# A change to a kernel

A Trainium2 kernel in raw Bass. Each change is traced through the code before it is run; then its result is given, and at the end why.

## The inputs

From the reference program:

~~~python
D_MODEL = 1024
BATCH = 1
SEQ = 256
DEPTH = 1
DEC_BATCH = 1
DEC_SEQ = 64
PAST_LEN = 128
CHUNK = 64
A_HEADS = 8
A_DK = 128
A_DV = 128
D_A = A_HEADS * A_DK
D_B = D_MODEL // 2
CONV_K = 31
N_EXPERTS = 16
N_GROUPS = 4
EXP_PER_GROUP = N_EXPERTS // N_GROUPS
TOP_K = 2
D_FF = D_MODEL
MASK_SCORE = -1.0e4
N_IN = 4 * D_A + 2 * D_B + 2 * D_MODEL
SPLITS = [D_A, 2 * D_A, 3 * D_A, 4 * D_A, 4 * D_A + D_B, 4 * D_A + 2 * D_B,
          4 * D_A + 2 * D_B + D_MODEL]
DN_ALPHA = (2 * DEPTH) ** 0.25
DN_BETA = (8 * DEPTH) ** -0.25
LN_EPS = 1e-5
kernel_name = "hgrn2_conformer_gated_moe_stream_step"
_drawn_inputs = setup_inputs
def setup_inputs(seed: int = 0) -> dict:
    key = jax.random.key(seed)
    ks = jax.random.split(key, 32)
    n = lambda i, s: jax.random.normal(ks[i], s, jnp.float32)
    return {
        "x_prompt": n(0, (BATCH, SEQ, D_MODEL)),
        "x_sample": n(1, (DEC_BATCH, DEC_SEQ, D_MODEL)),
        "state_hgrn": 0.3 * n(2, (DEPTH, DEC_BATCH, A_HEADS, A_DK, A_DV)),
        "state_conv": 0.5 * n(3, (DEPTH, DEC_BATCH, CONV_K - 1, D_B)),
        "ln_in_g": 1.0 + 0.05 * n(4, (D_MODEL,)),
        "ln_in_b": 0.05 * n(5, (D_MODEL,)),
        "w_in": n(6, (DEPTH, D_MODEL, N_IN)) * D_MODEL ** -0.5,
        "lb_logits": 0.5 * n(7, (DEPTH, D_A)),
        "hg_norm_g": 1.0 + 0.05 * n(8, (DEPTH, A_DV)),
        "w_o_a": n(9, (DEPTH, D_A, D_MODEL)) * (D_A ** -0.5 * DN_BETA),
        "conv_w": n(10, (DEPTH, CONV_K, D_B)) * CONV_K ** -0.5,
        "conv_b": 0.02 * n(11, (DEPTH, D_B)),
        "cn_g": 1.0 + 0.05 * n(12, (DEPTH, D_B)),
        "cn_b": 0.05 * n(13, (DEPTH, D_B)),
        "w_o_b": n(14, (DEPTH, D_B, D_MODEL)) * (D_B ** -0.5 * DN_BETA),
        "w_out": n(15, (DEPTH, D_MODEL, D_MODEL)) * (D_MODEL ** -0.5 * DN_BETA),
        "ln1_g": 1.0 + 0.05 * n(16, (DEPTH, D_MODEL)),
        "ln1_b": 0.05 * n(17, (DEPTH, D_MODEL)),
        "w_router": n(18, (D_MODEL, N_EXPERTS)) * D_MODEL ** -0.5,
        "router_bias": 0.01 * n(19, (N_EXPERTS,)),
        "w_gate_e": n(20, (DEPTH, N_EXPERTS, D_MODEL, D_FF)) * D_MODEL ** -0.5,
        "w_up_e": n(21, (DEPTH, N_EXPERTS, D_MODEL, D_FF)) * D_MODEL ** -0.5,
        "w_down_e": n(22, (DEPTH, N_EXPERTS, D_FF, D_MODEL)) * (D_FF ** -0.5 * DN_BETA),
        "ln2_g": 1.0 + 0.05 * n(23, (DEPTH, D_MODEL)),
        "ln2_b": 0.05 * n(24, (DEPTH, D_MODEL)),
    }
def setup_inputs(seed=0):
    import zlib
    import numpy as np
    out = dict(_drawn_inputs(seed))
    spreads = {}
    factors = {'state_hgrn': 6.875, 'hg_norm_g': 4.051, 'conv_b': 4.279, 'cn_g': 4.054, 'cn_b': 3.331}
    for name, (base, spread) in spreads.items():
        noise = np.random.default_rng([zlib.crc32(name.encode()), seed]).standard_normal(out[name].shape)
        drawn = base * np.exp(spread * noise) if base else spread * noise
        out[name] = __import__('jax').numpy.asarray(drawn.astype(out[name].dtype))
    for name, factor in factors.items():
        out[name] = (out[name] * factor).astype(out[name].dtype)
    return out
~~~

## The kernel

This version passes the check below. Parts that the changes do not touch are left out, as marked.

~~~python
from contextlib import ExitStack
import concourse.bass as bass
from concourse import mybir
F32 = mybir.dt.float32
F32R = mybir.dt.float32r
BF16 = mybir.dt.bfloat16
I32 = mybir.dt.int32
ALU = mybir.AluOpType
ACT = mybir.ActivationFunctionType
AX_X = mybir.AxisListType.X
P = 128
D = 1024
KT = D // P
SEQ, DEC = 256, 64
T = SEQ + DEC
HEADS = 8
DB = 512
CT = DB // P
TAPS = 31
HALO = TAPS - 1
UW = HALO + SEQ + HALO + DEC
CW = UW - HALO
NE = 16
GR = 4
CAP = 64
PAIRS = NE // 2
ROUNDS = T // CAP
RING = 4
# ... lines 29 to 36 left out
COFF = {"ident": 0, "reset": 128, "tri": 128 + T, "i64": 256 + T, "i16": 320 + T, "i4": 336 + T}
CWID = 340 + T
Q0, F0, V0, G0, UA0, UB0, GA0, GB0 = 0, D, 2 * D, 3 * D, 4 * D, 4 * D + DB, 5 * D, 6 * D
def shape_constants():
# ... lines 41 to 46 left out
    c[:, COFF["tri"]:COFF["tri"] + P] = np.triu(np.ones((P, P)), 1)
    c[:, COFF["i64"]:COFF["i64"] + CAP] = np.arange(CAP)
    c[:, COFF["i16"]:COFF["i16"] + NE] = np.arange(NE)
# ... lines 50 to 56 left out
LOGIT_BANKS = [6, 7, 4]
# ... lines 58 to 72 left out
def build(nc, a, o):
    with ExitStack() as ctx:
# ... lines 75 to 85 left out
        ones_t = sb("ones", [P, P])
        ones = ones_t[:, :]
# ... lines 88 to 104 left out
        ps = ctx.enter_context(nc.psum_tensor("ps", [P, 8, 512], F32))
# ... lines 106 to 114 left out
        tri = cst[:, COFF["tri"]:COFF["tri"] + P]
        i64 = cst[:, COFF["i64"]:COFF["i64"] + CAP]
        i16 = cst[:, COFF["i16"]:COFF["i16"] + NE]
# ... lines 118 to 130 left out
        X = [ring[:, 0, b].rearrange("p k n -> p (k n)")[:, 0:XW] for b in range(2)]
# ... lines 132 to 145 left out
        b2, yaccf, wrt, rb, L16, S16, Z16, M16, N16, O1, O2, GT16, PS6, G3, G4, rt, cur, cnt, cnti, eXT0, ehs, eh, ehT, eos, ePm, eGm, eGT = carve(
            0, D, 3 * D, KT * NE, NE, *[48] * 8, 72, 24, 24, 144, 18, 20, 4, KT * P, D, D, KT * P, D, 384, 384, 384)
# ... lines 148 to 156 left out
        rt = rt.rearrange("p (w t n) -> p w t n", w=3, t=3)
# ... lines 158 to 186 left out
        logit_done, route_step, lmax_ready, lexp_ready, chosen, pos_done, routed = (
            sem(n) for n in ("logit_done", "route_step", "lmax_ready", "lexp_ready", "chosen", "pos_done", "routed"))
# ... lines 189 to 222 left out
        def bcast(v, n):
            return v.rearrange("(o n) -> o n", o=1).to_broadcast([P, n])
        @block.sync
        def _(sp):
# ... lines 227 to 303 left out
            sp.dma_start(rb, bcast(a["router_bias"], NE)).then_inc(rb_in, 16)
# ... lines 305 to 323 left out
        def _(pe):
            def mm(out, lhsT, rhs, start, stop):
                return pe.matmul(out, lhsT, rhs, start=start, stop=stop)
# ... lines 327 to 333 left out
            def to_features(src, ready, done, copied, banks, first=0, end=3):
                for t in range(first, end):
                    n = TILES[t][1]
                    pe.wait_ge(ready, t + 1)
                    for hf in range(2):
# ... lines 339 to 341 left out
                        for k in range(4):
                            last = pe.transpose(ps[:, bank, k * P:k * P + n], src[0:n, t, (4 * hf + k) * P:(4 * hf + k + 1) * P], ident[0:n, 0:n])
                        last.then_inc(done, 1)
            to_features(x0, x0_ready, x0T_done, x0T_sb, X0_BANKS)
            def project(bank, hi, lo):
                for k in range(KT):
                    for j, (w, x) in enumerate(((hi, xhk), (lo, xhk), (hi, xlk))):
                        last = mm(ps[:, bank, 0:T], w[:, k * P:k * P + P], x[:, k, :], k == 0 and j == 0, k == KT - 1 and j == 2)
                return last
# ... lines 351 to 369 left out
            def cur_v(i, b, first):
# ... lines 371 to 373 left out
                for t, (t0, n) in enumerate(TILES):
                    for k in range(KT):
                        last = mm(ps[0:n, 3, t * P:t * P + P], xT[:, k, t0:t0 + n], sh[:, b, 3, k, :], k == 0, k == KT - 1)
                last.then_inc(h["v_done"], 1)
            def levels(i, b, t, first):
# ... lines 379 to 384 left out
                for lv in range(8):
# ... lines 386 to 393 left out
                    last = mm(ps[0:n, 4 + lv // 4, (lv % 4) * P:(lv % 4) * P + n], lo, ro, True, True)
                last.then_inc(h["a_done"], 1)
            def prev_kT(i, b, first):
# ... lines 397 to 399 left out
                for t, (t0, n) in enumerate(TILES):
                    last = pe.transpose(ps[0:n, 7, t * P:t * P + P], hkde[:, t0:t0 + n], ident)
                last.then_inc(h["kT_done"], 1)
            def prev_states(i, b):
# ... lines 404 to 406 left out
                for t, (t0, n) in enumerate(TILES):
                    last = mm(ps[:, 7, t * P:t * P + P], hkT[0:n, t, :], hV[0:n, t, :], True, True)
                last.then_inc(h["s_done"], 1)
            def prev_out(i, b, first):
# ... lines 411 to 417 left out
                mm(ps[:, 6, 0:128], hV[:, 0, :], hAS[:, 0, :], True, True)
                mm(ps[:, 6, 128:256], hSA, hqeb[:, 128:256], True, False)
                mm(ps[:, 6, 128:256], hV[:, 1, :], hAS[:, 1, :], False, True)
                mm(ps[:, 6, 256:320], hSst[:, b, :], hqeb[:, 256:320], True, False)
                pe.wait_ge(h["as_ready"], 3 * n1 + 3)
                mm(ps[:, 6, 256:320], hV[0:64, 2, :], hAS[0:64, 2, 0:64], False, True).then_inc(h["o_done"], 1)
            def rms(i, b):
# ... lines 425 to 427 left out
                mm(ps[:, 2, 0:T], ones, hosq, True, True).then_inc(h["rms_done"], 1)
# ... lines 429 to 466 left out
            pe.wait_ge(h["rstd_ready"], 7)
            pe.wait_ge(h["sg_ready"], 8)
            pe.wait_ge(h["v_sb"], 8)
            conv_value(0)
            prev_out(3, 1, False)
            conv_gate(0)
            pe.wait_ge(h["osq_ready"], 8)
            pe.wait_ge(h["am_ready"], 24)
            mm(ps[:, 4, 0:T], ones, hosq, True, True).then_inc(h["rms_done"], 1)
            conv_value(1)
            conv_gate(1)
            pe.wait_ge(h["so_ready"], 8)
            conv_value(2)
            conv_gate(2)
            pe.wait_ge(u_ready, 1)
            conv_value(3)
            conv_gate(3)
            pe.wait_ge(h["o_out"], 9)
            def tail(i, b, first):
                if not first:
                    pe.wait_ge(m_ready, 2 * i + b - 1)
                for s in range(2):
                    pe.wait_ge(tlo_ready, 4 * i + 2 * b + s + 1)
                    project(3 * b + s, t_hi[1 - b][s][1], t_lo[1 - b][s][1])
                pe.wait_ge(wt_in[b], i * 16 + 16)
                for k in range(KT):
                    last = mm(ps[:, 3 * b + 2, 0:T], stl[:, b, 16 + k, :], oT[:, k, :], k == 0, k == KT - 1)
                last.then_inc(t_done, 1)
            pe.wait_ge(u_ready, 4)
            tail(0, 0, True)
            tail(0, 1, True)
            with pe.Fori(1, 3) as i:
                tail(i, 0, False)
                tail(i, 1, False)
            pe.wait_ge(conv_done, 4)
            for c in range(CT):
                last = mm(ps[:, 6, 0:CW], ones, cT[:, c, :], c == 0, c == CT - 1)
            last.then_inc(cmean_done, 1)
            tail(3, 0, False)
            pe.wait_ge(csq_ready, 1)
            for c in range(CT):
                last = mm(ps[:, 7, 0:CW], ones, csq[:, c, :], c == 0, c == CT - 1)
            last.then_inc(cvar_done, 1)
            tail(3, 1, False)
            pe.wait_ge(crs_ready, 1)
            for s in range(2):
                for c in range(CT):
                    last = pe.transpose(ps[0:HALO, 6 + s, c * P:c * P + P], utail[:, c, s, :], ident)
            last.then_inc(tailT_done, 1)
            pe.wait_ge(m_ready, 7)
            pe.wait_ge(cn_ready, 8)
            pe.wait_ge(wb_in, 64)
            for d in range(KT):
                if d == 2:
                    pe.wait_ge(m_ready, 8)
                if d >= 4:
                    pe.wait_ge(mb_ready, d - 3)
                for k in range(CT):
                    last = mm(ps[:, (1, 2, 4, 5)[d % 4], 0:T], sob[k][:, d * P:d * P + P], cn[:, k, :], k == 0, k == CT - 1)
                last.then_inc(yb_done, 1)
            pe.wait_ge(mb_ready, 8)
            pe.wait_ge(wo_in, 16)
            for t, (t0, n) in enumerate(TILES):
                for k in range(KT):
                    for hf in range(2):
                        last = mm(ps[0:n, 2 * t + hf, :], mT[:, k, t0:t0 + n], so[:, k, hf * 512:hf * 512 + 512], k == 0, k == KT - 1)
                    if k == 0:
                        for kk in range(KT):
                            mm(ps[0:n, 2 * t + kk // 4, (kk % 4) * P:(kk % 4) * P + P], xT[:, kk, t0:t0 + n], alI, False, False)
                last.then_inc(mix_done, 1)
            def logits(t):
                t0, n = TILES[t]
                pe.wait_ge(x1T_sb, 2 * t + 2)
                for k in range(KT):
                    last = mm(ps[0:n, LOGIT_BANKS[t], 0:NE], x1T[:, k, t0:t0 + n], wrt[:, k, :], k == 0, k == KT - 1)
                last.then_inc(logit_done, 1)
            pe.wait_ge(wrt_in, 16)
            to_features(x1, x1_ready, x1T_done, x1T_sb, X1_BANKS, 0, 2)
            logits(0)
            to_features(x1, x1_ready, x1T_done, x1T_sb, X1_BANKS, 2, 3)
# ... lines 547 to 555 stand in the diff
            def both(bank, lhs, g):
                for kk in range(4):
                    k = 4 * (g % 2) + kk
                    for hf in range(2):
                        for m in range(2):
                            last = mm(ps[64 * m:64 * m + 64, bank + hf, :], lhs[:, k, 64 * m:64 * m + 64], ring[:, g % RING, m, kk, hf * 512:hf * 512 + 512],
                                      k == 0, k == KT - 1)
                return last
            def group(g, i):
                pe.wait_ge(group_in[g % RING], 32 * (12 // RING) * i + 32 * (g // RING) + 32)
            def gather(n, b, y_used):
                pe.wait_ge(e["pick_ready"], n + 1)
                if y_used is not None:
                    pe.wait_ge(e["y_added"], y_used)
                for k in range(KT):
                    for t in range(3):
                        last = mm(ps[:, 4 + k // 4, (k % 4) * P:(k % 4) * P + P], x1[:, t, k * P:k * P + P], ePm[:, t, :], t == 0, t == 2)
                last.then_inc(e["eXT_done"], 1)
            def gate(n, i, b):
                pe.wait_ge(e["eXT_a"], n + 1)
                pe.wait_ge(e["eXT_b"], n + 1)
                for g in range(6 * b, 6 * b + 2):
                    group(g, i)
                    both(0, eXT[b], g).then_inc(e["group_used"], 1)
            def up(i, b):
                for g in range(6 * b + 2, 6 * b + 4):
                    group(g, i)
                    both(2, eXT[b], g).then_inc(e["group_used"], 1)
            def hidden_T(n):
                pe.wait_ge(e["eh_ready"], n + 1)
                for k in range(KT):
                    last = pe.transpose(ps[:, k // 4, (k % 4) * P:(k % 4) * P + P], eh[:, k * P:k * P + P], ident)
                last.then_inc(e["ehT_done"], 1)
                pe.wait_ge(e["gpick_ready"], n + 1)
                for t, (_, c) in enumerate(TILES):
                    last = pe.transpose(ps[:, 2, t * P:t * P + c], eGm[0:c, t, :], ident[0:c, 0:c])
                last.then_inc(e["eGT_done"], 1)
            def down(n, i, b):
                pe.wait_ge(e["ehT_a"], n + 1)
                pe.wait_ge(e["ehT_b"], n + 1)
                for g in range(6 * b + 4, 6 * b + 6):
                    group(g, i)
                    both(6, ehT, g).then_inc(e["group_used"], 1)
            def scatter(n):
                pe.wait_ge(e["eos_ready"], n + 1)
                pe.wait_ge(e["eGT_sb"], n + 1)
                for t, (_, c) in enumerate(TILES):
                    for hf in range(2):
                        j = 2 * t + hf
                        if j >= 2:
                            pe.wait_ge(e["y_added"], 6 * n + j - 1)
                        mm(ps[0:c, 4 + j % 2, :], eGT[:, t, 0:c], eos[:, hf * 512:hf * 512 + 512], True, True).then_inc(e["y_done"], 1)
            def expert_pair(i, b, begin=False, end=False):
                n = 2 * i + b
                gate(n, i, b)
                if not begin:
                    scatter(n - 1)
                up(i, b)
                if not end:
                    gather(n + 1, 1 - b, None if begin else 6 * n)
                hidden_T(n)
                down(n, i, b)
            gather(0, 0, None)
            expert_pair(0, 0, begin=True)
            expert_pair(0, 1)
            with pe.Fori(1, PAIRS // 2 - 1) as i:
                expert_pair(i, 0)
                expert_pair(i, 1)
            expert_pair(PAIRS // 2 - 1, 0)
            expert_pair(PAIRS // 2 - 1, 1, end=True)
            scatter(PAIRS - 1)
            def late_pair(i, b):
                n = 2 * i + b
                gather(n, b, 6 * n)
                gate(n, i, b)
                up(i, b)
                hidden_T(n)
                down(n, i, b)
                scatter(n)
            more = pe.value_load(flag[0:1, :], min_val=0, max_val=1)
            with pe.If(more != 0):
                with pe.Fori(1, ROUNDS) as r:
# ... lines 638 to 641 left out
        def _(act):
# ... lines 643 to 731 left out
            def tile_exp(i, b, first):
# ... lines 733 to 737 left out
                for t, (t0, c) in enumerate(TILES):
                    last = act.activation(hkde[:, t0:t0 + c], hb[:, t0:t0 + c], ACT.Exp, scale=-1.0, bias=hb[:, t0 + c - 1:t0 + c])
                    signal(act, last, h["kde_ready"], 3 * n + t + 1)
# ... lines 741 to 916 left out
        def _(pool):
            cc = Chain(pool, h["hc_pool"], 12)
            pc = Chain(pool, h["hp_pool"], 6)
            def key_decay(i, b):
# ... lines 921 to 923 left out
                for lv, hs in enumerate(LV):
# ... lines 925 to 927 left out
                    ins = pool.tensor_tensor(xv, bv[:, :, hs - 1:hs].to_broadcast([P, w // (2 * hs), hs]), bv[:, :, 0:hs], ALU.subtract)
# ... lines 929 to 995 left out
        def _(dve):
# ... lines 997 to 1000 left out
            step(dve.memset(ones, 1.0))
# ... lines 1002 to 1055 left out
            def level_decay(i, b):
                n = 2 * i + b
                for lv, hs in enumerate(LV):
# ... lines 1059 to 1061 left out
                    ins = dve.tensor_tensor(xv[:, :, hs:2 * hs], bv[:, :, hs:2 * hs], bv[:, :, hs - 1:hs].to_broadcast([P, w // (2 * hs), hs]), ALU.subtract)
# ... lines 1063 to 1200 left out
            tail(3, 0)
            dve.wait_ge(crs_ready, 1)
            for c in range(CT):
                ins = dve.tensor_tensor(cT[:, c, :], cT[:, c, :], crs, ALU.mult)
                if c < CT - 1:
                    step(ins)
            signal(dve, ins, cz_ready, 1)
            tail(3, 1)
            step(dve.tensor_scalar(alI, ident, ALPHA, None, ALU.mult))
            bc = Chain(dve, mb_step)
            for d in range(KT):
                dve.wait_ge(yb_done, d + 1)
                bc(dve.tensor_tensor(t12[:, d % 2, :], ps[:, (1, 2, 4, 5)[d % 4], 0:T], sgb[:, d, :], ALU.mult))
                signal(dve, dve.tensor_tensor(mT[:, d, :], mT[:, d, :], t12[:, d % 2, :], ALU.add), mb_ready, d + 1)
            def stats1(t, n):
                dve.wait_ge(mix_done, t + 1)
                norm_stats([ps[0:n, 2 * t, :], ps[0:n, 2 * t + 1, :]], t, n, step)
                signal(dve, dve.bn_aggr(mv[0:n, t, :], stats[0:n, t, :, :].rearrange("p s n -> p (s n)")), var1, t + 1)
            def apply1(t, n):
                norm_apply(x1[0:n, t, :], ps[0:n, 2 * t:2 * t + 2, :].rearrange("p b n -> p (b n)"), t, n, gb1[0:n, 0, :], gb1[0:n, 1, :], rstd1, x1_ready, step)
            step(dve.memset(x1[DEC:P, 2, :], 0.0))
            dve.wait_ge(gb1_in, 32)
            stats1(0, 128)
            apply1(0, 128)
            stats1(1, 128)
            apply1(1, 128)
            stats1(2, 64)
            apply1(2, 64)
            rs = Chain(dve, route_step)
            rs(dve.memset(L16, 0.0))
            for t, (_, n) in enumerate(TILES):
                dve.wait_ge(logit_done, t + 1)
                rs(dve.tensor_copy(L16[0:n, t, :], ps[0:n, LOGIT_BANKS[t], 0:NE]))
            mx = cnt[:, 0:3]
            w3 = [P, 3, NE]
            def b3(v):
                return v.rearrange("p (t o) -> p t o", o=1).to_broadcast(w3)
            def bi(v):
                return v.rearrange("p (o n) -> p o n", o=1).to_broadcast(w3)
            rs(dve.tensor_reduce(mx, L16, AX_X, ALU.max))
            signal(dve, dve.tensor_tensor(L16, L16, b3(mx), ALU.subtract), lmax_ready, 1)
            dve.wait_ge(lexp_ready, 1)
            rs(dve.tensor_reduce(mx, L16, AX_X, ALU.add))
            rs(dve.reciprocal(mx, mx))
            rs(dve.tensor_tensor(S16, L16, b3(mx), ALU.mult))
            dve.wait_ge(rb_in, 16)
            rs(dve.tensor_tensor(Z16, S16, bi(rb), ALU.add))
            zg = Z16.rearrange("p t (g s) -> p (t g) s", g=GR)
            rs(dve.tensor_tensor(PS6[:, :, 0:3], zg[:, :, 0:3], zg[:, :, 1:4], ALU.add))
            rs(dve.tensor_tensor(PS6[:, :, 3:5], zg[:, :, 0:2], zg[:, :, 2:4], ALU.add))
            rs(dve.tensor_tensor(PS6[:, :, 5:6], zg[:, :, 0:1], zg[:, :, 3:4], ALU.add))
            gsc, gone = G3[:, 0:3, :], G3[:, 3:6, :]
            rs(dve.tensor_reduce(gsc.rearrange("p t g -> p (t g)"), PS6, AX_X, ALU.max))
            def first_best(score, one, idx, n, work):
                wide = [P, 3, n]
                bb = lambda v: v.rearrange("p (t o) -> p t o", o=1).to_broadcast(wide)
                ib = idx.rearrange("p (o n) -> p o n", o=1).to_broadcast(wide)
                rs(dve.tensor_reduce(mx, score, AX_X, ALU.max))
                rs(dve.tensor_tensor(one, score, bb(mx), ALU.is_equal))
                rs(dve.scalar_tensor_tensor(work, one, -1.0e3, ib, ALU.mult, ALU.add))
                rs(dve.tensor_reduce(mx, work, AX_X, ALU.min))
                rs(dve.tensor_tensor(one, work, bb(mx), ALU.is_equal))
            first_best(gsc, gone, i4, GR, G4[:, 0:3, :])
            def by_group(v):
                return v.rearrange("p t (g o) -> p (t g) o", o=1).to_broadcast([P, 3 * GR, NE // GR])
            mg = M16.rearrange("p t (g s) -> p (t g) s", g=GR)
            rs(dve.tensor_tensor(mg, zg, by_group(gone), ALU.mult))
            rs(dve.tensor_scalar(G4[:, 0:3, :], gone, -MASK_SCORE, MASK_SCORE, ALU.mult, ALU.add))
            rs(dve.tensor_tensor(mg, mg, by_group(G4[:, 0:3, :]), ALU.add))
            first_best(M16, O1, i16, NE, N16)
            rs(dve.scalar_tensor_tensor(M16, O1, -1.0e9, M16, ALU.mult, ALU.add))
            first_best(M16, O2, i16, NE, N16)
            rs(dve.tensor_tensor(rt[:, 1], O1, O2, ALU.add))
            signal(dve, dve.memset(rt[64:128, 1, 2, :], 0.0), chosen, 1)
            rs(dve.tensor_tensor(O1, O1, O2, ALU.add))
            rs(dve.tensor_tensor(GT16, O1, S16, ALU.mult))
            rs(dve.tensor_reduce(mx, GT16, AX_X, ALU.add))
            rs(dve.reciprocal(mx, mx))
            rs(dve.tensor_tensor(rt[:, 2], GT16, b3(mx), ALU.mult))
            rs(dve.memset(rt[64:128, 2, 2, :], 0.0))
# ... lines 1281 to 1286 stand in the diff
            pk = Chain(dve, e["pick_step"], 6)
            gk = Chain(dve, e["gpick_step"], 5)
            def picks(n, p):
                pk.turn(n)
                pk(dve.tensor_copy(cur, rt[:, :, :, bass.ds(2 * p, 2)]))
                for t in range(3):
                    for m in range(2):
                        ins = dve.tensor_scalar(ePm[:, t, 64 * m:64 * m + 64], i64, cur[:, 0, t, m:m + 1], cur[:, 1, t, m:m + 1], ALU.is_equal, ALU.mult)
                        if (t, m) != (2, 1):
                            pk(ins)
                signal(dve, ins, e["pick_ready"], n + 1)
                pk.end()
            def gate_picks(n, used=None):
                gk.turn(n)
                if used is not None:
                    dve.wait_ge(e["eGT_done"], used)
                for t in range(3):
                    for m in range(2):
                        ins = dve.tensor_scalar(eGm[:, t, 64 * m:64 * m + 64], i64, cur[:, 0, t, m:m + 1], cur[:, 2, t, m:m + 1], ALU.is_equal, ALU.mult)
                        if (t, m) != (2, 1):
                            gk(ins)
                signal(dve, ins, e["gpick_ready"], n + 1)
                gk.end()
            def gather_copy(n, b):
                dve.wait_ge(e["eXT_done"], n + 1)
                signal(dve, dve.tensor_copy(eXT[b][:, 4:8, :], ps[:, 5, :].rearrange("p (k n) -> p k n", k=4)), e["eXT_b"], n + 1)
            def hidden(n):
                dve.wait_ge(e["group_used"], 6 * n + 4)
                dve.wait_ge(e["silu_ready"], n + 1)
                signal(dve, dve.tensor_tensor(eh, ehs, ps[:, 2:4, :].rearrange("p b n -> p (b n)"), ALU.mult), e["eh_ready"], n + 1)
            def hidden_copy(n):
                dve.wait_ge(e["ehT_done"], n + 1)
                signal(dve, dve.tensor_copy(ehT[:, 4:8, :], ps[:, 1, :].rearrange("p (k n) -> p k n", k=4)), e["ehT_b"], n + 1)
            def add_outputs(n):
                for t, (_, c) in enumerate(TILES):
                    for hf in range(2):
                        j = 2 * t + hf
                        dve.wait_ge(e["y_done"], 6 * n + j + 1)
                        yv = yacc[0:c, t, hf * 512:hf * 512 + 512]
                        signal(dve, dve.tensor_tensor(yv, yv, ps[0:c, 4 + j % 2, :], ALU.add), e["y_added"], 6 * n + j + 1)
            def expert_pair(i, b, begin=False, end=False):
                n = 2 * i + b
                if not begin:
                    add_outputs(n - 1)
                gate_picks(n, None if begin else n)
                if not end:
                    picks(n + 1, n + 1)
                hidden(n)
                if not end:
                    gather_copy(n + 1, 1 - b)
                hidden_copy(n)
            def late_pair(i, r, b):
                n = 2 * (PAIRS // 2 * r + i) + b
                picks(n, 2 * i + b)
                gather_copy(n, b)
                gate_picks(n)
                hidden(n)
                hidden_copy(n)
                add_outputs(n)
            dve.wait_ge(yacc_ready, 3)
            dve.wait_ge(tail_stored, 32)
            picks(0, 0)
            count()
            gather_copy(0, 0)
            expert_pair(0, 0, begin=True)
            expert_pair(0, 1)
            with dve.Fori(1, PAIRS // 2 - 1) as i:
                expert_pair(i, 0)
                expert_pair(i, 1)
            expert_pair(PAIRS // 2 - 1, 0)
            expert_pair(PAIRS // 2 - 1, 1, end=True)
            add_outputs(PAIRS - 1)
            more = dve.value_load(flag[0:1, :], min_val=0, max_val=1)
            with dve.If(more != 0):
                with dve.Fori(1, ROUNDS) as r:
                    dve.tensor_scalar(rt[:, 0], rt[:, 0], float(-CAP), None, ALU.add).then_inc(h["round"], 1)
                    with dve.Fori(0, PAIRS // 2) as i:
                        dve.wait_ge(h["round"], r)
                        late_pair(i, r, 0)
                        late_pair(i, r, 1)
            ns = Chain(dve, norm_step)
# ... lines 1368 to 1384 left out
def kernel(**inputs):
# ... lines 1386 to 1396 left out
    for n in ("w_gate_e", "w_up_e", "w_down_e"):
        given[n] = _np.ascontiguousarray(given[n][0].reshape(2 * NE, 4, P, D).transpose(0, 2, 1, 3)).reshape(2 * NE, P, 4 * D)
# ... lines 1399 to 1406 left out
~~~

## The check

Each version is built for the chip and then run in the instruction-level simulator with its race detector on. The run must end, and the outputs must be finite and agree with the reference within bounds. A version can fail by a data race, a semaphore race, a deadlock, NaN or inf, wrong values, a read of memory that it has not written, or a refusal by the build. The simulator fills memory that was never written with NaN and refuses most reads of bytes that still belong to an earlier tile.

## Change 1, to the kernel above

~~~diff
--- before.py
+++ after.py
@@ -547,9 +547,9 @@
             logits(1)
             logits(2)
             pe.wait_ge(chosen, 1)
-            for t in range(3):
-                for s in range(t + 1):
-                    last = mm(ps[:, 0, t * NE:t * NE + NE], tri if s == t else ones, rt[:, 1, s, :], s == 0, s == t)
+            mm(ps[:, 0, 0:3 * NE], tri, rt[:, 1].rearrange("p t n -> p (t n)"), True, False)
+            mm(ps[:, 0, NE:3 * NE], ones, rt[:, 1, 0:1, :].to_broadcast([P, 2, NE]), False, False)
+            mm(ps[:, 0, 2 * NE:3 * NE], ones, rt[:, 1, 1, :], False, True).then_inc(pos_done, 1)
             for s in range(3):
                 last = mm(ps[:, 0, 3 * NE:4 * NE], ones, rt[:, 1, s, :], s == 0, s == 2)
             last.then_inc(pos_done, 1)
@@ -1281,6 +1281,7 @@
             dve.wait_ge(pos_done, 1)
             rs(dve.tensor_copy(rt[:, 0], ps[:, 0, 0:3 * NE].rearrange("p (t n) -> p t n", t=3)))
             def count():
+                dve.wait_ge(pos_done, 2)
                 rs(dve.tensor_reduce(cnt[:, 4:5], ps[:, 0, 3 * NE:4 * NE], AX_X, ALU.max))
                 rs(dve.tensor_scalar(cnt[:, 5:6], cnt[:, 4:5], float(CAP), None, ALU.is_gt))
                 signal(dve, dve.tensor_copy(flag, cnt[:, 5:6]), routed, 1)
~~~

### Trace

1. The diff, hunk by hunk.
- Hunk 1 (TensorE): six position matmuls into `ps[:, 0, 0:48]` become three, over columns 0:48, 16:48 and 32:48, with moving operands from `rt[:, 1]`. The third now increments `pos_done`. The count matmuls into `ps[:, 0, 48:64]` are unchanged and give a second increment.
- Hunk 2 (VectorE): `count()` gains `dve.wait_ge(pos_done, 2)` before it reads `ps[:, 0, 48:64]`.

2. Shapes. `rt` has 144 columns with w=3, t=3, so n = 16 and `rt[:, 1]` is columns 48:96. Merging `(t n)` gives one contiguous run of 48, matching output 0:48. The second matmul streams 2×16 = 32 columns into 16:48, and the third streams 16 into 32:48. Every output lies inside bank 0, under 512 columns. Operands are in SBUF and outputs in PSUM. The broadcast has step 0 on a later dim and stays inside the partition. The Trainium skill does not say whether TensorE accepts a step-0 moving operand, so no finding rests on it.

3. Are the values the same? Write r0, r1, r2 for `rt[:, 1, s, :]`. The old code gave tile 0 = tri·r0, tile 1 = ones·r0 + tri·r1, tile 2 = ones·r0 + ones·r1 + tri·r2. New matmul 1 (start) clears the bank's bits and writes tri·r0, tri·r1, tri·r2, setting bits on 0:48. Matmul 2 adds ones·r0 to tiles 1 and 2. Matmul 3 adds ones·r1 to tile 2. The sums agree, and they are small integers in fp32.

4. Does the count group damage the positions? Its `s == 0` matmul has start set. The Trainium skill, "PSUM — Partial Sum Buffer", states that such a matmul clears the written-bits of the bank and leaves the data. Nothing accumulates onto 0:48 afterwards in this group, so those columns keep their sums.

5. Who writes `rt[:, 1]` before the read? `rs(dve.tensor_tensor(rt[:, 1], O1, O2, ALU.add))` writes all 128 partitions and 48 columns, then the memset of `rt[64:128, 1, 2, :]` signals `chosen`. `pe.wait_ge(chosen, 1)` stands before matmul 1. The later VectorE writes go to `rt[:, 2]` (96:144) and `rt[:, 0]` (0:48), disjoint from the operand.

6. `pos_done` counted by hand. Before: one increment, on the last count matmul, value 1 after nine matmuls. After: value 1 when matmul 3 completes, value 2 when count matmul s = 2 completes. Matmuls complete in program order by the TensorE page of the Trainium skill, so value 1 always comes from matmul 3 and value 2 from the last count matmul. Both waits are met, so neither hangs. Other waits on `pos_done`, if any, lie in lines left out.

7. The read in `count()`. `dve.wait_ge(pos_done, 2)` puts the reduce of 48:64 after all three count matmuls. The next TensorE work, `gather(0, 0, None)`, writes banks 4 and 5. Bank 0 is next written in `gate(0, 0, 0)`, behind `pe.wait_ge(e["eXT_b"], n + 1)`, which `gather_copy(0, 0)` signals after the chained steps of `count()`. That read is ordered on both sides.

8. The unchanged copy. `dve.wait_ge(pos_done, 1)` followed by `dve.tensor_copy(rt[:, 0], ps[:, 0, 0:3 * NE]...)` now passes once matmul 3 is complete. Can TensorE still be writing bank 0 then? The count matmuls s = 0, 1, 2 follow matmul 3 with no wait between them and write `ps[:, 0, 48:64]` on all 128 partitions. The copy reads `ps[:, 0, 0:48]` on all 128 partitions: same bank, all four quadrants.

9. Does another line order them? The VectorE instructions between `chosen` and the copy are chained on `route_step` only. The wait for value 2 comes inside `count()`, called after the copy and `picks(0, 0)`. In the other direction, TensorE's next wait after `chosen` is `pick_ready` in `gather`, which comes after the count matmuls. The copy and the three count matmuls are unordered.

10. Do disjoint columns save it? The PSUM page named in step 4 states that two engines on one bank × quadrant collide whether they touch the same bytes or disjoint columns, and that semaphores must guard by bank. Columns 0:48 against 48:64 are therefore a bank conflict. In the old code the single increment followed every write to bank 0.

11. Weighing. Values, shapes, initialised reads and semaphore counts hold (steps 2 to 7). The step-0 moving operand is an open possibility of a refusal at build, with no stated rule behind it. The missing order between the VectorE read of bank 0 and the TensorE count writes follows from printed lines and exists on every schedule, even where timing happens to separate them. The forecast is a data race by PSUM bank conflict on bank 0.

Verdict before the run: it fails with a data race (chance of passing: 17 in 100).

### Result

The version failed with a data race.

~~~text
PsumBankConflict: PSUM bank conflict (core 0): DVE READ(ps) and the earlier PE WRITE(ps) both use PSUM bank 0, partitions 0-31, and nothing orders them: the earlier instruction is PE instruction #1891 and engine DVE is only synchronized with PE instructions through #1888.
Prior Instruction I-2042 :  PE Matmult out=[dt.float32@ps_set+48:[[4096, 128], [1, 16]]] in=[dt.float32@ar_set+4824:[[11950, 128], [1, 16]], dt.float32@ones_set:[[128, 128], [1, 128]]] start_tensor_calc=False stop_tensor_calc=True tile_size=(128, 128) tile_position=(0, 0)  update:S[pos_done]++1
Current Instruction I-6187 : DVE TensorCopy wait:S[pos_done]>=1 out=[dt.float32@ar_set+4744:[[11950, 128], [1, 48]]] in=[dt.float32@ps_set:[[4096, 128], [1, 48]]]  update:S[route_step]++1
~~~

## Trying a fix

Steps 8 to 10 found this. PE #1888 is the third position matmul, which `pos_done>=1` reaches; #1891, writing `ps_set+48`, is the last count matmul. DVE I-6187 reads the same bank. Counts need another bank; bank 6 is free and keeps the early copy.

~~~diff
--- before.py
+++ after.py
@@ -552,5 +552,5 @@
             mm(ps[:, 0, 2 * NE:3 * NE], ones, rt[:, 1, 1, :], False, True).then_inc(pos_done, 1)
             for s in range(3):
-                last = mm(ps[:, 0, 3 * NE:4 * NE], ones, rt[:, 1, s, :], s == 0, s == 2)
+                last = mm(ps[:, 6, 3 * NE:4 * NE], ones, rt[:, 1, s, :], s == 0, s == 2)
             last.then_inc(pos_done, 1)
             def both(bank, lhs, g):
@@ -1283,5 +1283,5 @@
             def count():
                 dve.wait_ge(pos_done, 2)
-                rs(dve.tensor_reduce(cnt[:, 4:5], ps[:, 0, 3 * NE:4 * NE], AX_X, ALU.max))
+                rs(dve.tensor_reduce(cnt[:, 4:5], ps[:, 6, 3 * NE:4 * NE], AX_X, ALU.max))
                 rs(dve.tensor_scalar(cnt[:, 5:6], cnt[:, 4:5], float(CAP), None, ALU.is_gt))
                 signal(dve, dve.tensor_copy(flag, cnt[:, 5:6]), routed, 1)
~~~

The early copy reads bank 0 while the counts write bank 6. VectorE read bank 6's logits before `chosen`; `down(0)` next writes it, behind `eXT_b`, signalled after `count()`. `pos_done` stays at two increments. Remaining risks are a left-out reader of bank 6 and an objection to reading columns 0:32 whose matmuls never set stop. Both look small. Chance of passing: 85 in 100.

The patched version passed the check.

The run shows that no unordered pair of bank 0 is left on the paths it executed and that bank 6 serves the counts; it also settles the forecast's doubt about columns 0:32, which were read without objection (the patched version was not run on a chip). The patch cures the fault and gives up neither the three position matmuls nor the early copy. Waiting for `pos_done` 2 before the copy would also serve, at the cost of the overlap.

## Why change 1 failed

The deciding rule is on the PSUM page named in step 4: two engines on one bank × quadrant collide even on disjoint columns. Before the change, the single increment sat on the last count matmul, so the copy followed all nine writes.

A chip would be harmed when the two overlap in time: that page reports status 1004 and mostly wrong data for a colliding read, here the token positions (not run on a chip).

The trace in hindsight. Step 8 decided it, by finding the count matmuls unordered against the copy released at `pos_done` 1, and step 10 supplied the bank rule; both hold. The open doubt of steps 2 and 11, a refusal of the step-0 moving operand, is settled for the build: the failing version reached the simulator, and the patched version keeps that matmul and passes. Its behaviour on a chip is not run. The sums of step 3 stand in the patched version too. Steps 7 and 9 rested partly on `Chain` and `signal`, whose definitions are left out.

To carry over. When a semaphore increment moves to an earlier matmul, list the matmuls that still follow it and do not wait for what the earlier value now releases, and compare their PSUM bank and quadrants, not their columns, with every read or write of PSUM by VectorE or ScalarE that the value releases.
